# A change to a kernel

A Trainium2 kernel in Tile. Each change is traced through the code before it is run; then its result is given, and at the end why.

## The inputs

From the reference program:

~~~python
D_MODEL = 1024
BATCH = 1
SEQ = 512
DEPTH = 1
DEC_BATCH = 8
DEC_SEQ = 1
PAST_LEN = 4096
PAGE_SIZE = 128
D_CONV_A = D_MODEL
K_A = 3
EXPAND = 2
D_INNER = EXPAND * D_MODEL
HEAD_DIM = 64
N_HEADS = D_INNER // HEAD_DIM
N_GROUPS = 4
HEADS_PER_GROUP = N_HEADS // N_GROUPS
D_STATE = 128
K_B = 4
CHUNK = 128
D_XBC = D_INNER + 2 * N_GROUPS * D_STATE
D_FF = 4 * D_MODEL
EPS = 1e-6
_SECTION_WIDTHS = [D_CONV_A, D_CONV_A, D_CONV_A, D_INNER, D_XBC, N_HEADS, D_MODEL, D_MODEL]
SPLIT_POINTS = [int(v) for v in np.cumsum(_SECTION_WIDTHS)[:-1]]
D_IN_PROJ = int(sum(_SECTION_WIDTHS))
kernel_name = 'hybrid_shortconv_ssd_decoder_step'
_drawn_inputs = setup_inputs
def setup_inputs(seed: int = 0) -> dict:
    key = jax.random.key(seed)
    ks = jax.random.split(key, 32)
    f32 = jnp.float32
    def nrm(k, shape, scale):
        return jax.random.normal(k, shape, f32) * scale
    Ld = DEPTH
    dt0 = jnp.exp(jax.random.uniform(ks[10], (Ld, N_HEADS), f32, math.log(1e-3), math.log(1e-1)))
    return {
        'x_prompt': nrm(ks[0], (BATCH, SEQ, D_MODEL), 1.0),
        'x_sample': nrm(ks[1], (DEC_BATCH, DEC_SEQ, D_MODEL), 1.0),
        'c_prompt': nrm(ks[2], (BATCH, D_MODEL), 1.0),
        'c_sample': nrm(ks[3], (DEC_BATCH, D_MODEL), 1.0),
        'state_shortconv': nrm(ks[4], (Ld, DEC_BATCH, K_A - 1, D_CONV_A), 1.0),
        'state_ssm_conv': nrm(ks[5], (Ld, DEC_BATCH, K_B - 1, D_XBC), 1.0),
        'state_ssm': nrm(ks[6], (Ld, DEC_BATCH, N_HEADS, HEAD_DIM, D_STATE), 0.5),
        'w_ada': nrm(ks[7], (Ld, D_MODEL, 6 * D_MODEL), 0.5 * D_MODEL ** -0.5),
        'b_ada': nrm(ks[8], (Ld, 6 * D_MODEL), 0.02),
        'norm1_g': 1.0 + nrm(ks[9], (Ld, D_MODEL), 0.05),
        'w_in': nrm(ks[11], (Ld, D_MODEL, D_IN_PROJ), D_MODEL ** -0.5),
        'conv_a_w': nrm(ks[12], (Ld, K_A, D_CONV_A), K_A ** -0.5),
        'w_a_out': nrm(ks[13], (Ld, D_CONV_A, D_MODEL), D_CONV_A ** -0.5),
        'conv_b_w': nrm(ks[14], (Ld, K_B, D_XBC), K_B ** -0.5),
        'conv_b_b': nrm(ks[15], (Ld, D_XBC), 0.02),
        'dt_bias': dt0 + jnp.log(-jnp.expm1(-dt0)),
        'a_log': jnp.log(jax.random.uniform(ks[16], (Ld, N_HEADS), f32, 1.0, 16.0)),
        'd_skip': 1.0 + nrm(ks[17], (Ld, N_HEADS), 0.1),
        'ssm_norm_g': 1.0 + nrm(ks[18], (Ld, D_INNER), 0.05),
        'w_b_out': nrm(ks[19], (Ld, D_INNER, D_MODEL), D_INNER ** -0.5),
        'w_o': nrm(ks[20], (Ld, D_MODEL, D_MODEL), D_MODEL ** -0.5),
        'norm2_g': 1.0 + nrm(ks[21], (Ld, D_MODEL), 0.05),
        'w_mlp1': nrm(ks[22], (Ld, D_MODEL, D_FF), D_MODEL ** -0.5),
        'w_mlp2': nrm(ks[23], (Ld, D_FF, D_MODEL), D_FF ** -0.5),
        'norm_f_g': 1.0 + nrm(ks[24], (D_MODEL,), 0.05),
    }
def setup_inputs(seed=0):
    import zlib
    import numpy as np
    out = dict(_drawn_inputs(seed))
    spreads = {}
    factors = {'d_skip': 7.04, 'ssm_norm_g': 6.596, 'norm2_g': 3.544}
    for name, (base, spread) in spreads.items():
        noise = np.random.default_rng([zlib.crc32(name.encode()), seed]).standard_normal(out[name].shape)
        drawn = base * np.exp(spread * noise) if base else spread * noise
        out[name] = __import__('jax').numpy.asarray(drawn.astype(out[name].dtype))
    for name, factor in factors.items():
        out[name] = (out[name] * factor).astype(out[name].dtype)
    return out
~~~

## The kernel

This version passes the check below. Parts that the changes do not touch are left out, as marked.

~~~python
from contextlib import ExitStack
import concourse.bass as bass
import concourse.tile as tile
from concourse import mybir
from concourse._compat import with_exitstack
from concourse.masks import make_identity, make_upper_triangular
F32 = mybir.dt.float32
F32R = mybir.dt.float32r
BF16 = mybir.dt.bfloat16
AF = mybir.ActivationFunctionType
ALU = mybir.AluOpType
AX = mybir.AxisListType
PSUM = bass.MemoryType.PSUM
DRAM = bass.MemoryType.DRAM
P = 128
D = 1024
KT = D // P
NP = 512
NS = 8
T = NP + NS
TH = T // 2
PART = ((256, 520), (0, 256))
PART_C = ((2, 3, 4), (0, 1))
NC = NP // P
# ... lines 25 to 27 left out
SLOT = 530
NSLOT = 63
EPS = 1e-6
PLAN = {'silu': [5, 10],
# ... lines 32 to 34 left out
 'state': [15, 21],
# ... lines 36 to 38 left out
 'split': [3, 3],
 'evac': 0,
 'order': {'scan3': 2, 'scan2': 5, 'scan1': 5, 'scan_w': -2, 'scan_m': 5},
# ... lines 42 to 52 left out
 'scale': [22, 37, 45, 55],
# ... lines 54 to 60 left out
 'last': [0, 2]}
# ... lines 62 to 64 left out
def tile_hybrid_step(
    ctx: ExitStack,
    tc: tile.TileContext,
    x_prompt, x_sample, c_prompt, c_sample, state_shortconv, state_ssm_conv, state_ssm,
    w_ada, b_ada, norm1_g, w_in, conv_a_w, w_a_out, conv_b_w, conv_b_b, dt_bias, a_log,
    d_skip, ssm_norm_g, w_b_out, w_o, norm2_g, w_mlp1, w_mlp2, norm_f_g,
    y_prompt, y_sample, nsc_prompt, nbc_prompt, nss_prompt, nsc_sample, nbc_sample, nss_sample,
):
    nc = tc.nc
    x_prompt, x_sample = x_prompt[0], x_sample.rearrange("b l d -> (b l) d")
    w_ada, w_in, w_a_out, w_b_out = w_ada[0], w_in[0], w_a_out[0], w_b_out[0]
    w_o, w_mlp1, w_mlp2 = w_o[0], w_mlp1[0], w_mlp2[0]
    V, S, G, PE, SY = nc.vector, nc.scalar, nc.gpsimd, nc.tensor, nc.sync
    cp = ctx.enter_context(tc.tile_pool(name="cp", bufs=1))
    wp = ctx.enter_context(tc.tile_pool(name="wp", bufs=3))
    ap = ctx.enter_context(tc.tile_pool(name="ap", bufs=NSLOT))
    sp = ctx.enter_context(tc.tile_pool(name="sp", bufs=4))
    pp = ctx.enter_context(tc.tile_pool(name="pp", bufs=2, space=PSUM))
    dp = ctx.enter_context(tc.tile_pool(name="dp", bufs=1, space=DRAM))
    ctx.enter_context(tc.manual_schedule(engines={
        mybir.EngineType.PE, mybir.EngineType.Activation, mybir.EngineType.DVE, mybir.EngineType.SP,
        mybir.EngineType.Pool}))
    uid = [0]
    def nm(s):
        uid[0] += 1
        return f"{s}_{uid[0]}"
    def const(shape, name, dtype=F32):
        return cp.tile(shape, dtype, name=name, tag=name)
    def act(name, dtype=F32):
        return ap.tile([P, SLOT], dtype, name=nm(name), tag="act", bufs=NSLOT)
    def pre(name):
        return ap.tile([P, SLOT], F32, name=nm(name), tag="pre", bufs=3)
    def small(shape, name):
        return sp.tile(shape, F32, name=nm(name), tag="small", bufs=4)
    def aux(name):
        return pp.tile([P, 512], F32, name=nm(name), tag="aux", bufs=4)
    def mmtile(name):
        return pp.tile([P, 2, 512], F32, name=nm(name), tag="mm", bufs=2)
    def halves(ap_):
        return ap_.rearrange("p (h c) -> p h c", h=2)
    def chunks(ap_):
        return ap_.rearrange("p (c q) -> p c q", c=NC)
    def tt(out, in0, in1, op):
        V.tensor_tensor(out=out, in0=in0, in1=in1, op=op)
    def stt(out, in0, scalar, in1, op0=ALU.mult, op1=ALU.add):
        V.scalar_tensor_tensor(out=out, in0=in0, scalar=scalar, in1=in1, op0=op0, op1=op1)
    def ts_(out, in0, s1, s2=None, op0=ALU.mult, op1=ALU.add):
        if s2 is None:
            V.tensor_scalar(out=out, in0=in0, scalar1=s1, scalar2=None, op0=op0)
        else:
            V.tensor_scalar(out=out, in0=in0, scalar1=s1, scalar2=s2, op0=op0, op1=op1)
    def a_copy(out, in_, func=AF.Copy, **kw):
        S.activation(out=out, in_=in_, func=func, **kw)
    def mm(out, lhsT, rhs, start=True, stop=True):
        PE.matmul(out, lhsT=lhsT, rhs=rhs, start=start, stop=stop)
    xa = {}
    def load_xa(c, h):
        xa[c, h] = t = act("xa")
        src = x_prompt[c * P:(c + 1) * P] if c < NC else x_sample
# ... lines 124 to 132 stand in the diff
    make_identity(nc, ident)
    cT = const([P, KT, 32], "cT")
    ssq = const([P, 5, 2], "ssq")
    G.memset(cT, 0.0)
    G.memset(ssq, 1.0)
    pw0, pw1, pw2 = act("pw"), act("pw"), act("pw")
    p1, p2, sta, stb = pw0[:, 0:P], pw0[:, P:2 * P], pw2[:, 0:P], pw2[:, P:2 * P]
    r0 = 0
    P1 = {}
    for keys, src, n in ((("b_ada",), b_ada[0].rearrange("(n p) -> n p", p=P), 48),
                         (("n1",), norm1_g[0].rearrange("(n p) -> n p", p=P), 8),
                         (("cbb",), conv_b_b[0].rearrange("(n p) -> n p", p=P), 24),
# ... lines 145 to 147 left out
        G.dma_start(out=p1[r0:r0 + n * len(keys), :], in_=src)
        for key in keys:
            P1[key] = r0
            r0 += n
    G.dma_start(out=p2[0:96, :], in_=conv_b_w[0].rearrange("k (n p) -> (k n) p", p=P))
    ones = const([P, P], "ones")
    G.memset(ones, 1.0)
    tri = const([P, P], "tri")
    make_upper_triangular(nc, tri, val=1.0, diag=True)
    wdt = act("wdt")[:, 0:256].rearrange("p (k n) -> p k n", n=32)
    G.dma_start(out=wdt, in_=w_in[:, C_DT:C_DT + 32].rearrange("(k p) n -> p k n", p=P))
    bc_rows = state_ssm_conv[0].rearrange("b k (t p) -> (b k t) p", p=P)
    G.dma_start(out=pw1[:, 0:384].rearrange("r (g p) -> r g p", p=P),
                in_=bc_rows[0:384].rearrange("(g r) p -> r g p", r=P))
    G.dma_start(out=pw1[0:120, 384:512], in_=bc_rows[384:504])
    G.dma_start(out=stb[0:72, :], in_=bc_rows[504:576])
    G.dma_start(out=sta, in_=state_shortconv[0].rearrange("b k (t p) -> (b k t) p", p=P))
    bias_h = const([P, 32], "bias_h")
    G.dma_start(out=bias_h, in_=dt_bias.partition_broadcast(P).rearrange("q o h -> q (o h)"))
    alog_h = const([P, 32], "alog_h")
    G.dma_start(out=alog_h, in_=a_log.partition_broadcast(P).rearrange("q o h -> q (o h)"))
    dsk_h = const([P, 32], "dsk_h")
    G.dma_start(out=dsk_h, in_=d_skip.partition_broadcast(P).rearrange("q o h -> q (o h)"))
    dtt = const([P, 5, 32], "dtt")
    G.memset(dtt, 0.0)
    wd = [act("wd", F32R)[:, 0:512].rearrange("p (k n) -> p k n", n=P) for _ in range(2)]
    for i in range(2):
# ... lines 175 to 198 stand in the diff
            ps2 = aux("padt")
            PE.transpose(ps2[:, 0:P], ms, ident)
            view = ps2[:, 0:P].rearrange("p (j r) -> p j r", j=4)
            for i, prm in enumerate(prms):
                m = const([P, 2, 9], f"mod_{prm}_{blk}")
                tt(m, view[:, 2 * i:2 * i + 2, 0:9],
                   par("b_ada", 8 * prm + 2 * blk, 2).unsqueeze(2).to_broadcast([P, 2, 9]), ALU.add)
                if gkey and prm in (1, 4):
                    stt(m, m, 1.0, par(gkey, 2 * blk, 2).unsqueeze(2).to_broadcast([P, 2, 9]), ALU.add, ALU.mult)
                mod[prm, blk] = m
        return rest
    def mp(prm, k):
        return mod[prm, k // 2][:, k % 2, 0:1]
    def msm(prm, k):
        return mod[prm, k // 2][:, k % 2, 1:9]
    wins, tiles, splits, rests = [], {}, {}, []
    hooks, mid, end = {}, 1, 3
    mats = {"in": w_in, "a": w_a_out, "b": w_b_out, "o": w_o, "m1": w_mlp1, "m2": w_mlp2}
    def win(mat, r0, c0, i, xs, evac=None, first=True, last=True, n1=TH):
        wins.append(((mat, r0, c0), i, xs, evac, first, last, n1))
    def load_w(key):
        if key not in tiles:
            mat, r0, c0 = key
            t = wp.tile([P, KT, 256], F32, name=nm("wt"), tag="w", bufs=3)
            SY.dma_start(out=t, in_=mats[mat][r0:r0 + D, c0:c0 + 256].rearrange("(k p) n -> p k n", p=P))
            tiles[key] = t
    def split_w(n):
        key, i = wins[n][0:2]
        src = tiles[key][:, :, i * P:(i + 1) * P]
        hi = wp.tile([P, KT, P], F32R, name=nm("wh"), tag="wh", bufs=3)
        lo = wp.tile([P, KT, P], F32R, name=nm("wl"), tag="wl", bufs=3)
# ... lines 230 to 236 stand in the diff
    def product_part(ps, n, ks, h):
        hi, lo = splits[n]
        xs, first, last = wins[n][2](), *wins[n][4:6]
        c0, c1 = PART[h]
        for k in ks:
            xh, xl = xs[k]
            for i, (w_, x_) in enumerate(((hi, xh), (hi, xl), (lo, xh))):
                mm(ps[:, 0, 0:c1 - c0], w_[:, k, :], x_[:, c0:c1], first and k == 0 and i == 0,
                   last and k == KT - 1 and i == 2)
    def product(ps, n, ks):
        hi, lo = splits[n]
        xs, first, last, n1 = wins[n][2](), *wins[n][4:7]
        for k in ks:
            xh, xl = xs[k]
            for i, (w_, x_) in enumerate(((hi, xh), (hi, xl), (lo, xh))):
                for h in range(2):
# ... lines 253 to 258 stand in the diff
        a_copy(hi[:, 0:n], v[:, 0:n])
        tt(lo[:, 0:n], v[:, 0:n], hi.bitcast(F32)[:, 0:n], ALU.subtract)
        return hi, lo
# ... lines 262 to 269 stand in the diff
    bexp = const([P, NS, NPAIR], "bexp")
    cexp = const([P, NS, NPAIR], "cexp")
    szs = const([P, NPAIR, NS], "szs")
    mst = const([P, 10, KT], "mst")
    xbc, szt = {}, {}
    ct, btok, cbm = {}, {}, {}
    ys = [None] * NPAIR
    def xbc_evac(ps, w, t):
# ... lines 278 to 286 stand in the diff
        xbc[t] = cv
        def finish():
            stt(cv[:, NP:T], raw[:, NP:T], par2[:, 72 + t:73 + t], pb[:, t, :])
            a_copy(cv[:, 0:T], cv[:, 0:T], AF.Silu)
            if t < 16:
                V.tensor_copy(out=xs_all[:, :, t], in_=cv[:, NP:T])
            else:
                g, dst = t % 4, bexp if t < 20 else cexp
                V.tensor_copy(out=dst[:, :, 4 * g:4 * g + 4], in_=cv[:, NP:T].unsqueeze(2).to_broadcast([P, NS, 4]))
        if t < 16:
            e = t % 2
            for key, f, args in (("silu", finish, ()), ("tok", scan1, (t,)), ("state", scan2, (t,)), ("out", scan3, (t,))):
                at(PLAN[key][e], w - e, f, *args)
        else:
            at(PLAN["bc_silu"][w > 4], w, finish)
            if t >= 20:
                at(PLAN["bc"][w > 4], w, bc_group, t - 20)
    def bc_group(g):
        bt, ct_ = xbc.pop(16 + g), xbc.pop(20 + g)
        pt, pcb = aux("pbt"), aux("pcb")
        for c in range(NC):
            cs = slice(c * P, (c + 1) * P)
            PE.transpose(pt[:, cs], bt[:, cs], ident)
            mm(pcb[:, cs], bt[:, cs], ct_[:, cs])
# ... lines 311 to 314 left out
    def scan_w(j):
        st = scan[j] = {}
        pab = [aux("pab") for _ in range(2)]
        for h in range(2):
            mm(pab[h], selb[:, 2 * j + h:2 * j + h + 1].to_broadcast([96, P]), at3)
        e2 = st["e2"] = act("e2")
        segs = st["seg"] = [act("seg") for _ in range(2)]
        for h in range(2):
            hd, rows, sv = 2 * j + h, slice(64 * h, 64 * h + 64), chunks(segs[h][:, 0:NP])
            tt(sv, chunks(pab[h]), acs[:, :, hd:hd + 1].to_broadcast([P, NC, P]), ALU.subtract)
            G.affine_select(out=sv, in_=sv, pattern=[[0, NC], [1, P]], compare_op=ALU.is_ge, fill=-1e30,
# ... lines 326 to 332 left out
    def scan1(j):
        hv, xT_, st = slice(2 * j, 2 * j + 2), xbc[j], scan[j]
        ptx = aux("ptx")
        for c in range(NC):
            PE.transpose(ptx[:, c * P:(c + 1) * P], xT_[:, c * P:(c + 1) * P], ident)
        pv = ptx.rearrange("p (c h e) -> p c h e", c=NC, h=2)
        for key, f in (("xdec", dd), ("xdt", dtt)):
            st[key] = act(key)
            tt(st[key][:, 0:NP].rearrange("p (c h e) -> p c h e", c=NC, h=2), pv,
               f[:, 0:NC, hv].unsqueeze(3).to_broadcast([P, NC, 2, 64]), ALU.mult)
    def scan2(j):
        g, st = j // 4, scan[j]
        pst = aux("pst")
        for c in range(NC):
            cs = slice(c * P, (c + 1) * P)
            mm(pst[:, cs], btok[g][:, cs], st["xdec"][:, cs])
# ... lines 349 to 354 left out
    def scan3(j):
        g, st, xT_, sz = j // 4, scan.pop(j), xbc.pop(j), szt.pop(j)
        hc, e2 = st["hc"], st["e2"]
        pyd, pyo = aux("pyd"), aux("pyo")
        for c in range(NC):
            cs = slice(c * P, (c + 1) * P)
            for h in range(2):
                mm(pyd[64 * h:64 * h + 64, cs], st["xdt"][:, c * P + 64 * h:c * P + 64 * h + 64], st["seg"][h][:, cs])
        for c in range(1, NC):
            cs = slice(c * P, (c + 1) * P)
            mm(pyo[:, cs], hc[:, (c - 1) * P:c * P], ct[g][:, cs])
        PE.transpose(pyo[:, 0:P], hc[:, 3 * P:4 * P], ident)
# ... lines 367 to 369 left out
        hf = sp.tile([P, P], F32, name=nm("hf"), tag="hf", bufs=2)
        a_copy(hf, pyo[:, 0:P])
        tt(y[:, P:NP], y[:, P:NP], e2[:, 0:384], ALU.add)
        tt(y[:, 0:NP], y[:, 0:NP], sz[:, 0:NP], ALU.mult)
        ys[j] = y
        at(end, cur[0] + 1, lambda: SY.dma_start(
            out=nss_prompt[0, 0, 2 * j:2 * j + 2].rearrange("h p n -> (h p) n"), in_=hf))
    def z_evac(ps, w, j):
        t = act("sz")
        a_copy(halves(t[:, 0:T]), ps[:, :, 0:TH], AF.Silu)
        V.tensor_copy(out=szs[:, j, :], in_=t[:, NP:T])
        szt[j] = t
    cg, acv, ya, yah = {}, {}, {}, []
    def ac_evac(ps, w, k):
        cg[k] = act("cg")
        a_copy(halves(cg[k][:, 0:T]), ps[:, :, 0:TH])
    def ah_evac(ps, w, k):
        m, cv = act("m"), act("acv")
        tt(halves(m[:, 0:T]), ps[:, :, 0:TH], halves(cg.pop(k)[:, 0:T]), ALU.mult)
        acv[k] = cv
        def finish():
            a_copy(cv[:, 0:NP], m[:, 0:NP], AF.Copy, scale=par("ca2", k))
            for kk in (1, 0):
                stt(cv[:, 2 - kk:NP], m[:, 0:NP - 2 + kk], par(f"ca{kk}", k), cv[:, 2 - kk:NP])
            stt(cv[:, NP:T], m[:, NP:T], par("ca2", k), pa[:, k, :])
            V.tensor_copy(out=mst[:, :, k], in_=m[:, NP - 2:T])
        at(end, w + 1, finish)
    def ab_evac(ps, w, k):
        t = ya[k] = acv.pop(k)
        tt(halves(t[:, 0:T]), ps[:, :, 0:TH], halves(t[:, 0:T]), ALU.mult)
# ... lines 400 to 402 left out
    def sample_prep():
# ... lines 404 to 407 left out
        pq = aux("pq")
        for i, t in enumerate((xs_all, bexp, cexp)):
            PE.transpose(pq[:, i * P:(i + 1) * P], t.rearrange("p b j -> p (b j)"), ident)
        for h in range(2):
            ts_(smp["x"][:, h * 64:(h + 1) * 64], pq[:, h * 64:(h + 1) * 64], sdt[:, 0, h:h + 1])
        V.tensor_copy(out=smp["b"], in_=pq[:, P:2 * P])
        V.tensor_copy(out=smp["c"], in_=pq[:, 2 * P:3 * P])
    def sample_load(q):
        smp[q] = pre("hn")
        SY.dma_start(out=smp[q][:, 0:512], in_=st_in[:, q * 512:(q + 1) * 512])
# ... lines 418 to 424 left out
        V.tensor_reduce(out=smp["y"][:, 4 * q:4 * q + 4], in_=v3(t1), op=ALU.add, axis=AX.X)
# ... lines 426 to 435 left out
        V.tensor_reduce(out=ysq, in_=yq.rearrange("p b (g j) -> p g b j", g=4), op=ALU.add, axis=AX.X)
# ... lines 437 to 442 left out
        V.tensor_copy(out=stg[:, 0:88].rearrange("p (r t) -> p r t", t=8), in_=rst[:, :, t0:t0 + 8])
# ... lines 444 to 470 left out
        V.reciprocal(out=r, in_=r)
# ... lines 472 to 498 left out
        V.tensor_copy(out=out[:, NP:T], in_=prs[:, 0:NS])
    def add_square(acc, t, first, n=T):
# ... lines 501 to 530 left out
        SY.dma_start(out=gate[k][:, 0:T], in_=gscr[k])
# ... lines 532 to 546 left out
        V.tensor_copy(out=x_[:, NP:T], in_=t)
# ... lines 548 to 550 left out
        SY.dma_start(out=xrs[k][:, 0:T], in_=xscr[k])
    def wo_evac(ps, w, k):
        x_ = act("x2")
# ... lines 554 to 558 left out
        V.tensor_copy(out=v[:, T:T + 9], in_=mod[3, k // 2][:, k % 2, :])
# ... lines 560 to 571 left out
    def make_u2(k):
        us, v, hi = small([P, NS], "us"), act("v2"), act("hi", F32R)
        rb, x_ = sq2[1], x2[k]
# ... lines 575 to 582 left out
    def make_u2_lo(k):
        v, hi = u3[k]
        lo = act("lo", F32R)
        stt(lo[:, 0:NP], v[:, 0:NP], mp(3, k), hi.bitcast(F32)[:, 0:NP], ALU.add, ALU.subtract)
        G.tensor_tensor(out=lo[:, NP:T], in0=v[:, NP:T], in1=hi.bitcast(F32)[:, NP:T], op=ALU.subtract)
# ... lines 588 to 596 left out
        V.tensor_copy(out=sh, in_=ps[:, 1, TH:TH + 9])
# ... lines 598 to 601 left out
    def m1_square(r):
        hi, lo = act("hi", F32R), act("lo", F32R)
# ... lines 604 to 628 left out
    def last_evac(ps, h):
        o, (c0, c1) = KT - 1, PART[h]
        x_ = x2[o]
# ... lines 632 to 654 left out
    def finish_tile(o, cs=range(5)):
# ... lines 656 to 659 left out
        pt, pts = aux("pt"), aux("pts")
        for c in cs:
            if c < NC:
                PE.transpose(pt[:, c * P:(c + 1) * P], x2[o][:, c * P:(c + 1) * P], ident)
            else:
                PE.transpose(pts[0:NS, 0:P], x2[o][:, NP:T], ident)
        for c in cs:
            n = P if c < NC else NS
            src = pt[:, c * P:(c + 1) * P] if c < NC else pts[0:NS, 0:P]
            tt(yo[c][h][0:n, i * P:(i + 1) * P], src, gbc[h][0:n, i * P:(i + 1) * P], ALU.mult)
    u = []
    U = lambda: u
    def in_pair(c0, evac, *keys):
        for i in range(2):
            win("in", 0, c0, i, U, lambda ps, w, i=i: evac(ps, w, keys[i]))
# ... lines 675 to 677 left out
    for i in range(8):
        if i % 4 == 0:
            bc_pairs(i // 2)
        for e in range(2):
            at(PLAN["decay"][e], len(wins), scan_w, 2 * i + e)
            at(PLAN["mask"][e], len(wins), scan_m, 2 * i + e)
        in_pair(C_X + 256 * i, xbc_evac, 2 * i, 2 * i + 1)
        in_pair(C_Z + 256 * i, z_evac, 2 * i, 2 * i + 1)
    W_A = len(wins)
    for q in range(4):
        for c0, evac in ((C_C, ac_evac), (C_H, ah_evac), (C_B, ab_evac)):
            in_pair(c0 + 256 * q, evac, 2 * q, 2 * q + 1)
    W_GA = len(wins)
    for q in range(4):
        in_pair(C_GA + 256 * q, g_evac, 2 * q, 2 * q + 1)
    W_GB = len(wins)
    for q in range(4):
        in_pair(C_GB + 256 * q, g_evac, 8 + 2 * q, 9 + 2 * q)
    W_AO = len(wins)
    for k in range(KT):
        win("a", 0, 256 * (k // 2), k % 2, lambda: yah, lambda ps, w, k=k: ao_evac(ps, w, k))
    W_BO = len(wins)
    for k in range(KT):
        for a in range(2):
            win("b", D * a, 256 * (k // 2), k % 2, lambda a=a: yn[8 * a:8 * a + 8],
                (lambda ps, w, k=k: bo_evac(ps, w, k)) if a else None, a == 0, a == 1)
    W_WO = len(wins)
    for k in range(KT):
        win("o", 0, 256 * (k // 2), k % 2, lambda: mg, lambda ps, w, k=k: wo_evac(ps, w, k))
    W_M = len(wins)
    W_U3 = W_M + PLAN["u3"]
    for hf_ in range(2):
        for q in range(16):
            late = len(wins) >= W_U3
            win("m1", 0, 2048 * hf_ + 256 * (q // 2), q % 2, lambda v=u3 if late else u2: v, m1_evac,
                n1=TH if late else SLOT - TH)
        for k in range(KT):
            for a in range(2):
                win("m2", 2048 * hf_ + D * a, 256 * (k // 2), k % 2, lambda a=a, h=hf_: hm[16 * h + 8 * a:16 * h + 8 * a + 8],
                    (lambda ps, w, k=k, h=hf_: m2_evac(ps, w, k, h)) if a else None, a == 0, a == 1)
    NW = len(wins)
    def split_ya(k):
        yah.append(split(ya.pop(k)))
    ada_w = {}
    def ada_load(prms, k):
        ada_w[prms, k] = []
        for prm in prms:
            for i in range(2):
                t = act("wa")
                SY.dma_start(out=t[:, 0:512], in_=w_ada[k * P:(k + 1) * P, D * prm + 512 * i:D * prm + 512 * i + 512])
                ada_w[prms, k].append(t)
    def ada_step(prms, k):
        if k == 0:
            ada_w[prms] = aux("pada")
        ps = ada_w[prms]
        for j, t in enumerate(ada_w.pop((prms, k))):
            mm(ps[32 * j:32 * j + 32, :], cT[:, k, :], t[:, 0:512], k == 0, k == KT - 1)
        if k == KT - 1:
            ms = act("ms")
            a_copy(ms[:, 0:512], ps)
            at(mid, cur[0] + 1, ada_finish, prms, ms)
    def ada_finish(prms, ms):
        ps = aux("padt")
        for s4 in range(4):
            PE.transpose(ps[:, s4 * P:(s4 + 1) * P], ms[:, s4 * P:(s4 + 1) * P], ident)
        view = ps.rearrange("p (s j r) -> p j s r", s=4, j=4)
        for i, prm in enumerate(prms):
            m = const([P, KT, 9], f"mod_{prm}")
            tt(m.rearrange("p (j s) r -> p j s r", s=4), view[:, 2 * i:2 * i + 2, :, 0:9],
               par("b_ada", 8 * prm, 8).rearrange("p (j s) -> p j s", s=4).unsqueeze(3).to_broadcast([P, 2, 4, 9]),
               ALU.add)
            if prm == 4:
                stt(m, m, 1.0, par("n2", 0, 8).unsqueeze(2).to_broadcast([P, KT, 9]), ALU.add, ALU.mult)
            for b in range(4):
                mod[prm, b] = m[:, 2 * b:2 * b + 2, :]
    for d, prms in zip(PLAN["ada"], ((2, 4), (3, 5))):
        for k in range(KT):
            at(d + 4 * k - PLAN["ada_load"], W_A, ada_load, prms, k)
            at(d + 4 * k, W_A, ada_step, prms, k)
    at(PLAN["prep"], W_A, sample_prep)
    for q in range(32):
        at(PLAN["slice"] + 4 * q - PLAN["slice_load"], W_A, sample_load, q)
        at(PLAN["slice"] + 4 * q, W_A, sample_slice, q)
    at(PLAN["slice"] + 4 * 31 + 2, W_A, sample_out)
    for i in range(3):
        at(PLAN["rows"] + 8 * i, W_GA, conv_states, 8 * i)
    at(PLAN["rows_a"], W_GA, conv_states_a)
    for k in range(KT):
        at(PLAN["ya"] + 4 * k, W_GB, split_ya, k)
        at(end, W_AO + k - 2, load_gate, k)
        at(end, W_BO + 2 * k - 1, load_gate, 8 + k)
    for g in range(4):
        for i in range(2):
            at(PLAN["square"] + 8 * g + 4 * i, W_GA, norm_a, g, i)
            at(PLAN["scale"][g] + 4 * i, W_GB, norm_c, g, i)
        at(PLAN["spread"][g], W_GB, norm_b, g)
    at(PLAN["rstd"], W_GB, norm_r)
    for k in range(KT):
        at(end, W_WO - 2 + k, load_x, k)
    at(2, W_M, norm2_r)
    at(0, W_M + 1, norm2_b)
    for k in range(KT):
        at(PLAN["make_u2"] + 4 * k, W_M, make_u2, k)
        at(PLAN["make_u2"] + 4 * k + PLAN["lo_u2"], W_M, make_u2_lo, k)
    at(end, W_M + 4, load_g)
    cur = [0]
    firsts = {}
# ... lines 785 to 791 stand in the diff
            state["load"] += 1
    def splits_to(n, whole=True):
        while state["split"] < NW and state["split"] <= n:
            split_w(state["split"])
            state["split"] += 1
# ... lines 797 to 809 stand in the diff
        n = P if c < NC else NS
        a_copy(junk[0:n, 0:512], xa[c, h][0:n, 0:512], AF.Square, accum_out=ssq[0:n, c, h:h + 1])
# ... lines 812 to 818 stand in the diff
    xT = []
    def x_tile(k):
        px = aux("px")
        for c in range(NC):
            PE.transpose(px[:, c * P:(c + 1) * P], xa[c, k // 4][:, (k % 4) * P:(k % 4 + 1) * P], ident)
        xT.append(act("xT"))
        V.tensor_copy(out=xT[k][:, 0:NP], in_=px)
    par1 = const([P, P], "par1")
    par2 = const([P, 96], "par2")
    xss = const([P, KT, NS], "xss")
# ... lines 829 to 837 stand in the diff
                     ident[0:NS, 0:NS])
    V.tensor_copy(out=xss, in_=pxs[:, 0:KT * NS].rearrange("p (k n) -> p k n", n=NS))
    for k in range(4, 6):
        x_tile(k)
    def par(key, i, n=1):
        return par1[:, P1[key] + i:P1[key] + i + n]
    ssum = const([P, 5], "ssum")
    tt(ssum, ssq[:, :, 0], ssq[:, :, 1], ALU.add)
    rst1 = const([P, 5], "rst1")
    ts_(ssum, ssum, 1.0 / D, EPS)
    rstd_small(ssum, 5, rst1)
    for k in range(6, KT):
        x_tile(k)
    prb, prs = aux("prb"), aux("prs")
    for c in range(NC):
        mm(prb[:, c * P:(c + 1) * P], rst1[:, c:c + 1].to_broadcast([P, P]), ident)
    mm(prs[:, 0:NS], rst1[0:NS, 4:5].to_broadcast([NS, P]), ident[0:NS, 0:NS])
    rb1 = act("rb1")
    xns = const([P, KT, NS], "xns")
    V.tensor_copy(out=rb1[:, 0:NP], in_=prb)
    tt(xns, xss, prs[:, 0:NS].unsqueeze(1).to_broadcast([P, KT, NS]), ALU.mult)
    for k in range(KT):
        V.tensor_copy(out=xT[k][:, NP:T], in_=xss[:, k, :])
    sel = const([96, 32], "sel")
    selb = const([96, 32], "selb", BF16)
    for q in range(3):
        V.tensor_copy(out=sel[32 * q:32 * q + 32, :], in_=ident[32 * q:32 * q + 32, 32 * q:32 * q + 32])
    V.tensor_copy(out=selb, in_=sel)
    ppar = aux("ppar")
    PE.transpose(ppar[:, 0:P], p1, ident)
    PE.transpose(ppar[:, P:P + 96], p2[0:96, :], ident[0:96, 0:96])
    V.tensor_copy(out=par1, in_=ppar[:, 0:P])
    V.tensor_copy(out=par2, in_=ppar[:, P:P + 96])
    def make_u(b):
        us = small([P, 2, NS], "us")
        tt(us, xns[:, 2 * b:2 * b + 2, :], mod[1, b][:, :, 1:9], ALU.mult)
        tt(us, us, mod[0, b][:, :, 1:9], ALU.add)
        vs = []
        for i in range(2):
            k = 2 * b + i
            v, hi = act("v"), act("hi", F32R)
            stt(v[:, 0:NP], xT[k][:, 0:NP], mp(1, k), rb1[:, 0:NP], ALU.mult, ALU.mult)
            a_copy(hi[:, 0:NP], v[:, 0:NP], AF.Identity, bias=mp(0, k))
            a_copy(hi[:, NP:T], us[:, i, :])
            vs.append((v, hi))
        for i in range(2):
            v, hi = vs[i]
            lo = act("lo", F32R)
            stt(lo[:, 0:NP], v[:, 0:NP], mp(0, 2 * b + i), hi.bitcast(F32)[:, 0:NP], ALU.add, ALU.subtract)
            tt(lo[:, NP:T], us[:, i, :], hi.bitcast(F32)[:, NP:T], ALU.subtract)
            u.append((hi, lo))
    pb = const([P, NXB, NS], "pb")
    pa = const([P, KT, NS], "pa")
    def cached_rows():
        ps, ps1 = aux("pcs"), aux("pcs")
        for g in range(4):
            n = P if g < 3 else 120
            PE.transpose(ps[:, g * P:g * P + n], pw1[0:n, g * P:(g + 1) * P], ident[0:n, 0:n])
        PE.transpose(ps1[:, 0:72], stb[0:72, :], ident[0:72, 0:72])
        PE.transpose(ps1[:, P:2 * P], sta, ident)
        v7 = ps[:, 0:504].rearrange("p (b k t) -> p b k t", k=3, t=NXB)
        v1 = ps1[:, 0:72].rearrange("p (b k t) -> p b k t", b=1, k=3)
        va = ps1[:, P:2 * P].rearrange("p (b k t) -> p b k t", k=2, t=KT)
        pbv, pav = pb.rearrange("p t b -> p b t"), pa.rearrange("p t b -> p b t")
        tmp = act("pbt")[:, 0:NXB * NS].rearrange("p (b t) -> p b t", t=NXB)
        for k in range(3):
            w_ = par2[:, 24 * k:24 * k + 24].unsqueeze(1)
            dst = tmp if k else pbv
            tt(dst[:, 0:7, :], v7[:, :, k, :], w_.to_broadcast([P, 7, NXB]), ALU.mult)
            tt(dst[:, 7:8, :], v1[:, :, k, :], w_, ALU.mult)
            if k:
                tt(pbv, pbv, tmp, ALU.add)
        tt(pbv, pbv, par("cbb", 0, 24).unsqueeze(1).to_broadcast([P, NS, NXB]), ALU.add)
        tmp = tmp[:, :, 0:KT]
        for k in range(2):
# ... lines 913 to 957 stand in the diff
    NH = 160
    dtf = dtt.rearrange("p c h -> p (c h)")
    da = const([P, 5, 32], "da")
    acs = const([P, NC, 32], "acs")
    dd = const([P, NC, 32], "dd")
    cd = const([P, NC, 32], "cd")
    at3 = const([96, 512], "at3", BF16)
    sdt = const([P, 2, 2], "sdt")
    dsb = act("dsb")
    def dt_a():
        for h in range(2):
            a_copy(dsb[0:64, h * TH:(h + 1) * TH], pdt[h][0:64, 0:TH])
    def dt_b():
        pdd = aux("pdd")
        for c in range(5):
            n = P if c < NC else NS
            mm(pdd[0:n, c * 32:(c + 1) * 32], dsb[0:64, c * P:c * P + n], sel[0:64, :])
        tt(dtt[:, 0:NC, :], pdd[:, 0:P].rearrange("p (c h) -> p c h", h=32),
           bias_h.unsqueeze(1).to_broadcast([P, NC, 32]), ALU.add)
        tt(dtt[0:NS, NC, :], pdd[0:NS, P:NH], bias_h[0:NS, :], ALU.add)
# ... lines 978 to 982 left out
        a_copy(e_, e_, AF.Exp, scale=-1.0)
        a_copy(na, alog_h, AF.Exp)
        ts_(s_, e_, 1.0, 2.0)
        V.reciprocal(out=s_, in_=s_)
        ts_(na, na, -1.0)
        gt = G.tensor_tensor
        gt(out=s_, in0=s_, in1=e_, op=ALU.mult)
        gt(out=q_, in0=s_, in1=s_, op=ALU.mult)
        G.tensor_scalar(out=e_, in0=q_, scalar1=2.0 / 17, scalar2=2.0 / 15, op0=ALU.mult, op1=ALU.add)
        for d in (13, 11, 9, 7, 5, 3, 1):
            gt(out=e_, in0=e_, in1=q_, op=ALU.mult)
            G.tensor_scalar(out=e_, in0=e_, scalar1=2.0 / d, scalar2=None, op0=ALU.add)
        gt(out=e_, in0=e_, in1=s_, op=ALU.mult)
    def dt_b2():
        na, e_ = smp.pop("na"), smp.pop("e")
        stt(dtf, dtf, 0.0, e_, ALU.max, ALU.add)
        tt(da, dtt, na.unsqueeze(1).to_broadcast([P, 5, 32]), ALU.mult)
        da3 = act("da3")[:, 0:384].rearrange("p (c r h) -> p c r h", r=3, h=32)
        V.tensor_copy(out=da3, in_=da[:, 0:NC, :].unsqueeze(2).to_broadcast([P, NC, 3, 32]))
        smp["da3"] = da3
        dscr = dp.tile([2, NS, 32], F32, name="dscr", tag="dscr")
        SY.dma_start(out=dscr[0], in_=dtt[0:NS, NC, :])
        SY.dma_start(out=dscr[1], in_=da[0:NS, NC, :])
        for i in range(2):
            SY.dma_start(out=sdt[:, i, :], in_=dscr[i].rearrange("b (j h) -> (b j) h", h=2))
    def dt_c():
        pac, pat3 = aux("pac"), aux("pat3")
        da_ = da[:, 0:NC, :].rearrange("p c h -> p (c h)")
        mm(pac[:, 0:P], tri, da_)
        mm(pac[:, P:2 * P], ones, da_)
        da3 = smp.pop("da3")
        for c in range(NC):
            mm(pat3[0:96, c * P:(c + 1) * P], da3[:, c].rearrange("p r h -> p (r h)"), tri)
        acf, ddf = acs.rearrange("p c h -> p (c h)"), dd.rearrange("p c h -> p (c h)")
        a_copy(acf, pac[:, 0:P])
        tt(ddf, pac[:, P:2 * P], acf, ALU.subtract)
        a_copy(ddf, ddf, AF.Exp)
        tt(ddf, ddf, dtf[:, 0:P], ALU.mult)
        a_copy(cd.rearrange("p c h -> p (c h)"), pac[:, P:2 * P], AF.Exp)
        a0, a1 = (act("a3")[0:96, 0:512] for _ in range(2))
        b0, b1 = (ap.tile([96, 512], BF16, name=nm("b3"), tag="act", bufs=NSLOT) for _ in range(2))
        a_copy(b0, pat3[0:96, :])
        tt(a0, pat3[0:96, :], b0, ALU.subtract)
        a_copy(b1, a0)
        tt(a1, a0, b1, ALU.subtract)
        V.tensor_copy(out=at3[0:32, :], in_=b0[0:32, :])
        V.tensor_copy(out=at3[32:64, :], in_=b1[32:64, :])
# ... lines 1030 to 1041 stand in the diff
        for q in range(4):
            if q == (1 if n == W_M + 1 else PLAN["evac" if early else "evac2"]) and wins[n - 1][3]:
                wins[n - 1][3](ps_of.pop(n - 1), n - 1)
            if q in PLAN["split" if early else "split2"]:
                splits_to(n + 2, q == PLAN["split" if early else "split2"][1])
# ... lines 1047 to 1054 stand in the diff
    for h in range(2):
        ps = mmtile("ps")
        for q in range(4):
            n = NW - 2 + q // 2
            product_part(ps, n, range(4 * (q % 2), 4 * (q % 2) + 4), h)
            run(NW - 2 + h, q)
            if h and q == PLAN["last"][0]:
                finish_tile(KT - 1, PART_C[0])
                last_rstd(0)
            if h and q == PLAN["last"][1]:
                last_out(0)
        last_evac(ps, h)
# ... lines 1067 to 1069 left out
_INS = ['x_prompt', 'x_sample', 'c_prompt', 'c_sample', 'state_shortconv', 'state_ssm_conv', 'state_ssm',
        'w_ada', 'b_ada', 'norm1_g', 'w_in', 'conv_a_w', 'w_a_out', 'conv_b_w', 'conv_b_b', 'dt_bias', 'a_log',
# ... lines 1072 to 1075 left out
def kernel(**inputs):
# ... lines 1077 to 1082 left out
    arrays, args = {}, []
    for name in _INS:
        a = _np.ascontiguousarray(inputs[name])
        arrays[f"in_{name}_dram"] = a
        args.append(nc.dram_tensor(f"in_{name}_dram", a.shape, _mybir.dt.from_np(a.dtype), kind="ExternalInput").ap())
    for i, (shape, dtype) in enumerate(_OUTS):
        dt = _mybir.dt.from_np(_np.dtype(dtype))
        args.append(nc.dram_tensor(f"out_{i}_dram", shape, dt, kind="ExternalOutput").ap())
    with _tile.TileContext(nc) as tc:
        tile_hybrid_step(tc, *args)
    r = _run(nc, [arrays], core_ids=[0])
    return tuple(r.results[0][f"out_{i}_dram"] for i in range(len(_OUTS)))
~~~

## The check

Each version is built for the chip and then run in the instruction-level simulator with its race detector on. The run must end, and the outputs must be finite and agree with the reference within bounds. A version can fail by a data race, a semaphore race, a deadlock, NaN or inf, wrong values, a read of memory that it has not written, or a refusal by the build. The simulator fills memory that was never written with NaN and refuses most reads of bytes that still belong to an earlier tile. Tile gives a tile its slot at its first write; tiles of one tag take their slots in the order in which the code first writes them, while other ready work may be reordered; a deadlock over slots is found when the kernel is built.

## Change 1, to the kernel above

~~~diff
--- before.py
+++ after.py
@@ -124,9 +124,9 @@
         SY.dma_start(out=t[0:P if c < NC else NS, 0:512], in_=src[:, h * 512:(h + 1) * 512])
     for c in range(2):
         load_xa(c, 0)
-    cl = wp.tile([P, KT, 256], F32, name="cl", tag="w", bufs=3).rearrange("p k n -> p (k n)")
-    SY.dma_start(out=cl[0:1, 0:D], in_=c_prompt)
-    SY.dma_start(out=cl[1:9, 0:D], in_=c_sample)
+    cl = act("cl")[0:18, 0:512]
+    SY.dma_start(out=cl[0:2, :], in_=c_prompt.rearrange("r (h n) -> (r h) n", h=2))
+    SY.dma_start(out=cl[2:18, :], in_=c_sample.rearrange("r (h n) -> (r h) n", h=2))
     for c, h in ((2, 0), (3, 0), (4, 0), (4, 1), (0, 1), (1, 1), (2, 1), (3, 1)):
         load_xa(c, h)
     ident = const([P, P], "ident")
@@ -175,24 +175,20 @@
         G.memset(wd[i].bitcast(F32), 0.0)
     mod = {}
     def load_ada(prms, blk):
-        out = []
-        for prm in prms:
-            c0 = D * prm + 256 * blk
-            for i in range(2):
-                half = []
-                for kh in range(2):
-                    t = act("wa")
-                    v = t[:, 0:512].rearrange("p (k n) -> p k n", n=P)
-                    SY.dma_start(out=v, in_=w_ada[512 * kh:512 * kh + 512, c0 + i * P:c0 + (i + 1) * P]
-                                 .rearrange("(k p) n -> p k n", p=P))
-                    half.append(v)
-                out.append(half)
+        out = {}
+        for kq in range(4):
+            for prm in prms:
+                c0 = D * prm + 256 * blk
+                v = out[prm, kq] = act("wa")[:, 0:512].rearrange("p (k n) -> p k n", n=256)
+                SY.dma_start(out=v, in_=w_ada[256 * kq:256 * kq + 256, c0:c0 + 256]
+                             .rearrange("(k p) n -> p k n", p=P))
         return out
     def ada_block(wt, prms, blk, gkey=None):
         ps = aux("pada")
         for k in range(KT):
             for j in range(4):
-                mm(ps[32 * j:32 * j + 32, 0:P], cT[:, k, :], wt[j][k // 4][:, k % 4, :], k == 0, k == KT - 1)
+                w_ = wt[prms[j // 2], k // 2][:, k % 2, (j % 2) * P:(j % 2 + 1) * P]
+                mm(ps[32 * j:32 * j + 32, 0:P], cT[:, k, :], w_, k == 0, k == KT - 1)
         ms = sp.tile([P, P], F32, name=nm("ms"), tag="ms", bufs=2)
         a_copy(ms, ps[:, 0:P])
         def rest():
@@ -230,7 +226,7 @@
         a_copy(hi, src)
         splits[n] = (hi, lo)
         def rest():
-            (G if n < 3 else V).tensor_tensor(out=lo, in0=src, in1=hi.bitcast(F32), op=ALU.subtract)
+            tt(lo, src, hi.bitcast(F32), ALU.subtract)
         rests.append(rest)
     def half(ps, h):
         return ps[h] if isinstance(ps, list) else ps[:, h, :]
@@ -253,6 +249,33 @@
                     nh = n1 if h else TH
                     mm(half(ps, h)[:, 0:nh], w_[:, k, :], x_[:, h * TH:h * TH + nh],
                        first and k == 0 and i == 0, last and k == KT - 1 and i == 2)
+    parts, spilled = {}, {}
+    def load_half(pair, kh):
+        key = wins[2 * pair][0]
+        mat, r0, c0 = key
+        if key not in tiles:
+            tiles[key] = wp.tile([P, KT, 256], F32, name=nm("wt"), tag="w", bufs=3)
+        SY.dma_start(out=tiles[key][:, 4 * kh:4 * kh + 4, :],
+                     in_=mats[mat][r0 + 512 * kh:r0 + 512 * kh + 512, c0:c0 + 256].rearrange("(k p) n -> p k n", p=P))
+    def split_half(n, kh):
+        key, i = wins[n][0:2]
+        src = tiles[key][:, 4 * kh:4 * kh + 4, i * P:(i + 1) * P]
+        hi, lo = (act(x, F32R)[:, 0:512].rearrange("p (k n) -> p k n", n=P) for x in ("hh", "hl"))
+        a_copy(hi, src)
+        tt(lo, src, hi.bitcast(F32), ALU.subtract)
+        parts[n, kh] = hi, lo
+    def product_half(ps, n, ks, first, last):
+        xs = wins[n][2]()
+        for k in ks:
+            hi, lo = parts[n, k // 4]
+            xh, xl = xs[k]
+            for i, (w_, x_) in enumerate(((hi, xh), (hi, xl), (lo, xh))):
+                for h in range(2):
+                    mm(half(ps, h)[:, 0:TH], w_[:, k % 4, :], x_[:, h * TH:(h + 1) * TH],
+                       k == first and i == 0, k == last and i == 2)
+    def spill(ps, n):
+        spilled[n] = act("spl")
+        a_copy(halves(spilled[n][:, 0:T]), ps[:, :, 0:TH])
     def split(v, n=T):
         hi = act("hi", F32R)
         lo = act("lo", F32R)
@@ -262,8 +285,8 @@
     def at(q, w, fn, *args):
         hooks.setdefault(4 * w + q, []).append((fn, args))
     def run(w, q):
-        while 4 * w + q in hooks:
-            for fn, args in sorted(hooks.pop(4 * w + q), key=lambda h: PLAN["order"].get(h[0].__name__, 0)):
+        while hooks and min(hooks) <= 4 * w + q:
+            for fn, args in sorted(hooks.pop(min(hooks)), key=lambda h: PLAN["order"].get(h[0].__name__, 0)):
                 fn(*args)
     rst = const([P, 11, NXB], "rst")
     xs_all = const([P, NS, NPAIR], "xs_all")
@@ -278,9 +301,15 @@
         raw, cv = act("raw"), act("cv")
         views = ([(halves(raw[:, 0:T]), halves(cv[:, 0:T]), ps[:, :, 0:TH])] if not isinstance(ps, list) else
                  [(raw[:, h * TH:(h + 1) * TH], cv[:, h * TH:(h + 1) * TH], ps[h][:, 0:TH]) for h in range(2)])
-        for r_, c_, p_ in views:
-            a_copy(r_, p_)
-            a_copy(c_, p_, AF.Identity, scale=par2[:, 72 + t:73 + t], bias=par("cbb", t))
+        sp_ = spilled.pop(w, None)
+        for h, (r_, c_, p_) in enumerate(views):
+            if sp_ is None:
+                a_copy(r_, p_)
+                a_copy(c_, p_, AF.Identity, scale=par2[:, 72 + t:73 + t], bias=par("cbb", t))
+            else:
+                tt(r_, p_, sp_[:, h * TH:(h + 1) * TH], ALU.add)
+        if sp_ is not None:
+            a_copy(cv[:, 0:T], raw[:, 0:T], AF.Identity, scale=par2[:, 72 + t:73 + t], bias=par("cbb", t))
         for k in (2, 1, 0):
             stt(cv[:, 3 - k:NP], raw[:, 0:NP - 3 + k], par2[:, 24 * k + t:24 * k + t + 1], cv[:, 3 - k:NP])
         V.tensor_copy(out=rst[:, :, t], in_=raw[:, NP - 3:T])
@@ -785,7 +814,7 @@
     for n, wn in enumerate(wins):
         firsts.setdefault(wn[0], n)
     load_order = sorted(firsts, key=lambda k: firsts[k])
-    state = {"load": 0, "split": 0}
+    state = {"load": 3, "split": 6}
     def loads_to(n):
         while state["load"] < len(load_order) and firsts[load_order[state["load"]]] <= n:
             load_w(load_order[state["load"]])
@@ -797,13 +826,16 @@
         while whole and rests:
             rests.pop(0)()
     A1 = (0, 1)
-    loads_to(0)
+    load_half(0, 0)
     ada_w[A1, 0] = load_ada(A1, 0)
     ada_w[A1, 1] = load_ada(A1, 1)
-    loads_to(2)
-    for b in (2, 3):
-        ada_w[A1, b] = load_ada(A1, b)
-    loads_to(4)
+    load_half(1, 0)
+    load_half(2, 0)
+    ada_w[A1, 2] = load_ada(A1, 2)
+    load_half(0, 1)
+    ada_w[A1, 3] = load_ada(A1, 3)
+    load_half(1, 1)
+    load_half(2, 1)
     dmy = const([P, 1], "dmy")
     junk = pre("junk")
     def x_square(c, h):
@@ -812,7 +844,7 @@
     a_copy(dmy, ident[:, 0:1], AF.Silu)
     for c in range(2):
         x_square(c, 0)
-    a_copy(cl[0:9, 0:D], cl[0:9, 0:D], AF.Silu)
+    a_copy(cl, cl, AF.Silu)
     a_copy(dmy, ident[:, 0:1], AF.Sqrt)
     for c, h in ((2, 0), (3, 0), (4, 0), (4, 1), (0, 1), (1, 1), (2, 1), (3, 1)):
         x_square(c, h)
@@ -829,9 +861,10 @@
     for k in range(4):
         x_tile(k)
     pc = aux("pc")
-    for k in range(KT):
-        PE.transpose(pc[:, k * 32:k * 32 + 9], cl[0:9, k * P:(k + 1) * P], ident[0:9, 0:9])
-    V.tensor_copy(out=cT[:, :, 0:9], in_=pc[:, 0:256].rearrange("p (k r) -> p k r", r=32)[:, :, 0:9])
+    for k in range(4):
+        PE.transpose(pc[:, k * 32:k * 32 + 18], cl[:, k * P:(k + 1) * P], ident[0:18, 0:18])
+    V.tensor_copy(out=cT[:, :, 0:9].rearrange("p (h k) r -> p k r h", h=2),
+                  in_=pc[:, 0:P].rearrange("p (k x) -> p k x", x=32)[:, :, 0:18].rearrange("p k (r h) -> p k r h", h=2))
     pxs = aux("pxs")
     for k in range(KT):
         PE.transpose(pxs[:, k * NS:(k + 1) * NS], xa[4, k // 4][0:NS, (k % 4) * P:(k % 4 + 1) * P],
@@ -913,45 +946,69 @@
             tt(tmp if k else pav, va[:, :, k, :], par(f"ca{k}", 0, 8).unsqueeze(1).to_broadcast([P, NS, KT]), ALU.mult)
         tt(pav, pav, tmp, ALU.add)
     xscr = dp.tile([KT, P, T], F32, name="xscr", tag="xscr")
-    start_ps = [mmtile("ps"), mmtile("ps"), [aux("ps") for _ in range(2)]]
-    def start_product(n, b):
-        product(start_ps[n], n, (2 * b, 2 * b + 1))
-    def start_u(b, n):
-        splits_to(n)
-        ada_block(ada_w.pop((A1, b)), A1, b, "n1")()
-        make_u(b)
     def keep_warm(n):
         pw = aux("pw")
         for _ in range(n):
             mm(pw[:, 0:P], ident, ident)
-    start_u(0, 1)
+    def ada_now(b):
+        return ada_block(ada_w.pop((A1, b)), A1, b, "n1")
+    ps_of = {}
+    for n in range(2):
+        split_half(n, 0)
+    ada_now(0)()
+    make_u(0)
     keep_warm(8)
     for n in range(2):
-        start_product(n, 0)
-    start_u(1, 2)
-    start_product(2, 0)
+        ps_of[n] = mmtile("ps")
+        product_half(ps_of[n], n, (0, 1), 0, 3)
+    cached_rows()
+    ada_now(1)()
+    make_u(1)
+    for n in (2, 3):
+        split_half(n, 0)
     for n in range(2):
-        start_product(n, 1)
-    start_u(2, 2)
-    start_product(2, 1)
-    start_u(3, 2)
-    cached_rows()
-    for n in range(3):
-        start_product(n, 2)
-    for n in range(3):
-        start_product(n, 3)
-    for k in range(KT):
+        product_half(ps_of[n], n, (2, 3), 0, 3)
+        spill(ps_of.pop(n), n)
+    for n in (4, 5):
+        split_half(n, 0)
+    ps_of[2] = mmtile("ps")
+    product_half(ps_of[2], 2, range(4), 0, 3)
+    spill(ps_of.pop(2), 2)
+    rest2 = ada_now(2)
+    ps_of[3] = mmtile("ps")
+    product_half(ps_of[3], 3, (0, 1), 0, 3)
+    rest2()
+    make_u(2)
+    product_half(ps_of[3], 3, (2, 3), 0, 3)
+    spill(ps_of.pop(3), 3)
+    ps_of[4] = mmtile("ps")
+    product_half(ps_of[4], 4, range(4), 0, 7)
+    rest3 = ada_now(3)
+    ps_of[5] = mmtile("ps")
+    product_half(ps_of[5], 5, (0, 1), 0, 7)
+    rest3()
+    make_u(3)
+    for n in range(2):
+        split_half(n, 1)
+    product_half(ps_of[5], 5, (2, 3), 0, 7)
+    loads_to(6)
+    for k in range(4):
         SY.dma_start(out=xscr[k], in_=xT[k][:, 0:T])
-    for i in range(2):
-        src = wdt[:, 4 * i:4 * i + 4, :]
-        a_copy(wd[i][:, :, 0:32], src)
-        tt(wd[i][:, :, 32:64], src, wd[i].bitcast(F32)[:, :, 0:32], ALU.subtract)
-    pdt = [aux("pdt") for _ in range(2)]
-    for k in range(KT):
+    loads_to(8)
+    for k in range(4, KT):
+        SY.dma_start(out=xscr[k], in_=xT[k][:, 0:T])
+    pdt = []
+    def dt_product():
         for i in range(2):
-            for h in range(2):
-                mm(pdt[h][:, 0:TH], wd[k // 4][:, k % 4, :], u[k][i][:, h * TH:(h + 1) * TH],
-                   k == 0 and i == 0, k == KT - 1 and i == 1)
+            src = wdt[:, 4 * i:4 * i + 4, :]
+            a_copy(wd[i][:, :, 0:32], src)
+            tt(wd[i][:, :, 32:64], src, wd[i].bitcast(F32)[:, :, 0:32], ALU.subtract)
+        pdt.extend(aux("pdt") for _ in range(2))
+        for k in range(KT):
+            for i in range(2):
+                for h in range(2):
+                    mm(pdt[h][:, 0:TH], wd[k // 4][:, k % 4, :], u[k][i][:, h * TH:(h + 1) * TH],
+                       k == 0 and i == 0, k == KT - 1 and i == 1)
     dcol = const([P, NPAIR], "dcol")
     V.tensor_copy(out=dcol[0:64, :], in_=dsk_h[0:64, 0:32:2])
     V.tensor_copy(out=dcol[64:P, :], in_=dsk_h[64:P, 1:32:2])
@@ -1030,12 +1087,33 @@
         V.tensor_copy(out=at3[64:96, :], in_=a1[64:96, :])
     for q, f in zip(PLAN["dt"], (dt_b, dt_b2, dt_c)):
         at(q, 3, f)
-    ps_of = dict(enumerate(start_ps))
     for n in range(2):
+        ps_of[n] = [aux("ps") for _ in range(2)]
+        product_half(ps_of[n], n, (4, 5), 4, 7)
+    for n in range(2):
+        product_half(ps_of[n], n, (6, 7), 4, 7)
+        split_half(2 + n, 1)
+        cur[0] = n
         wins[n][3](ps_of.pop(n), n)
-        splits_to(3 + n)
+    dt_product()
     dt_a()
-    for n in range(3, NW - 2):
+    for n in range(2, 6):
+        cur[0] = n
+        if n == 2:
+            ps_of[n] = [aux("ps") for _ in range(2)]
+        first = 4 if n < 4 else 0
+        for q in (2, 3):
+            if q == 2 and n < 4:
+                split_half(n + 2, 1)
+            if q == 2 and n >= 4:
+                splits_to(n + 2)
+            if n == 3 and q == 2:
+                ps_of[n] = [aux("ps") for _ in range(2)]
+            product_half(ps_of[n], n, (2 * q, 2 * q + 1), first, 7)
+            if q == 2 and n > 2:
+                wins[n - 1][3](ps_of.pop(n - 1), n - 1)
+            run(n, q)
+    for n in range(6, NW - 2):
         cur[0] = n
         loads_to(n + 6)
         early = n < 40
@@ -1047,8 +1125,7 @@
             if q == 0:
                 ps_of[n] = mmtile("ps") if wins[n][4] else ps_of.pop(n - 1)
             product(ps_of[n], n, (2 * q, 2 * q + 1))
-            for w in ([2, 3] if n == 3 and q == mid else [1, 2, 3] if n == 3 and q == end else [n]):
-                run(w, q)
+            run(n, q)
     cur[0] = NW - 2
     splits_to(NW - 1)
     wins[NW - 3][3](ps_of.pop(NW - 3), NW - 3)
~~~

### Trace

1. The hunks, in order.
   - `cl` moves from tag "w" to an `act` slot as 18 rows of 512.
   - `load_ada` and `ada_block` hold [2, 256] pieces keyed `(prm, kq)`.
   - The `split_w` residual always runs on the Vector engine.
   - New `load_half`, `split_half`, `product_half` and `spill` use tags "w" and "act".
   - `run` drains every hook key up to the current one.
   - `xbc_evac` adds a spilled partial sum.
   - `state` starts at load 3, split 6, and the early loads come as halves.
   - The SiLU and transposes of `cl` take the new layout.
   - The start sequence is rewritten. `dt_product` becomes a function, and windows 0 to 5 get their own loops.

2. Layout of `cl`. `c_prompt.rearrange("r (h n) -> (r h) n", h=2)` fills rows 0 and 1. `c_sample` fills rows 2 to 17. Row 2r+h therefore holds columns 512h to 512h+511 of row r, for r = 0..8. Transpose k writes `pc[:, k * 32:k * 32 + 18]`, so column 32k+2r+h on partition p holds feature 512h+128k+p. The copy sends it to `cT[:, 4h+k, r]`, whose feature is 128(4h+k)+p, which is the same number. Only 18 of each 32 columns are read, and all 18 are written. Both operands have three free dims, as the `p c h e` operands elsewhere do. The identity slice is 18 by 18, matching the 18 input partitions. Columns 9 to 31 of `cT` keep `G.memset(cT, 0.0)`.

3. Ada weights. For k=5, j=3: `wt[1, 2][:, 1, 128:256]`. Piece kq=2 starts at row 512, its k%2=1 gives rows 640 to 767, which is tile 5. Column half 1 of prm 1 is what j=3 carried before. k=0, j=0 and k=7, j=3 give pieces (0,0) and (1,3), both loaded. The count stays at 8 tiles per block.

4. Half weights. `load_half(p, kh)` writes k planes 4kh..4kh+3 from rows 512kh onward. `split_half(n, kh)` reads just those planes. Window n uses pair n//2, and both halves of pairs 0, 1 and 2 are loaded before any split. `product_half` takes `parts[n, k // 4]` and plane `k % 4`, so k=6 gives part 1, plane 2, which is row 768. The operands are F32R on both sides, and lo is the difference from `hi.bitcast(F32)`, as in `split_w`.

5. Do accumulation flags survive the splitting?
   - Windows 0 to 3 first run k=0..3 with start at k=0 and stop at k=3. `spill` then copies both halves out.
   - The second part uses `first` = 4 and `last` = 7 in fresh banks.
   - Windows 4 and 5 start at k=0 in `mmtile`s. In the later loop `first = 4 if n < 4 else 0` yields 0 for them, so k=4..7 never starts again and accumulation continues.
   - Each half occupies its own bank, so no other group's start clears its bits; the Trainium skill's PSUM page ties that clearing to the bank and the quadrants written.

6. Are u tiles present when used? u gets entries 0,1 from `make_u(0)`, 2,3 from `make_u(1)`, 4..7 from `make_u(2)` and `make_u(3)`. Windows 0 and 1 use (0,1) after the first and (2,3) after the second. Windows 2 to 5 use at most k=3 before `make_u(3)`. k=4 to 7 begin only after all four. `rest2()` and `rest3()` run before their `make_u`, so `mod[0, b]` and `mod[1, b]` exist.

7. PSUM tags. "mm" has 2 tiles of two banks: 0 and 1, both spilled; then 2, spilled; 3, spilled; then 4 and 5 held. "aux" has 4. Windows 0 and 1 take all four together, and no other aux tile is written until evacuation 0. Evacuations 0 and 1 free them before `dt_product` takes two, and `dt_a` reads those before window 2 takes two. At n=3, q=2, window 3 takes two while window 2 still holds two. That is exactly four. Evacuation 2 then precedes `run(3, 2)`, leaving two for hooks such as `dt_b` (`pdd`). Window 4's mm tile is evacuated at n=5, and window 5's at n=6, q=0, before window 6 asks.

8. Tag "w", 3 slots. Pairs 0, 1 and 2 fill it. `loads_to(6)` takes pair 3, needing pair 0, whose last reads are `split_half(0, 1)` and `split_half(1, 1)`, written earlier. `loads_to(8)` takes pair 4, needing pair 1, whose last reads, `split_half(2, 1)` and `split_half(3, 1)`, are written later. Does this close a cycle? The SP queue stalls there, with the stores of `xT[4..7]` behind it. Those splits need the pair 1 halves (loaded earlier), products 0 and 1 (u and parts ready) and act slots. None needs the stalled stores unless act slots run out, which step 9 counts.

9. Act tiles live, in code order. xa 10, `cl` 1, pw 3, wdt 1, wd 2 make 17; ada adds 32, for 49. `x_tile(0..3)` reaches at most 53, the peak of this stretch; the first four xa then go. After the eight xT, `rb1` and the release of `p1`/`p2`: pw1, pw2, wdt, wd 2, ada 32, xT 8, rb1 = 46. Two split halves give 50, block 0's ada leaves 42, `make_u` peaks at 48. Later blocks each free 8 and add 4 u tiles plus splits. At `loads_to(6)`: u 16, wdt and wd 3, spills 4, halves 4, xT 8 = 35. If xT 4..7 stay, `raw`, `cv` and the four split tiles of windows 2 and 3 keep it far below 63. The stall in step 8 therefore ends at `split_half(3, 1)`.

10. Evacuation with spill. `wins[n][3](ps_of.pop(n), n)` passes w=n, the key of `spilled`. Windows 0 to 3 arrive as lists, so each view is [P, 260] against `sp_[:, h * TH:(h + 1) * TH]`; one input is PSUM, one SBUF. `cv` then comes from the whole `raw`, before the taps update it. Windows 4 and 5 are not in `spilled` and keep the three-dim view. `par2` and `pb` are written earlier, the latter by `cached_rows()`, which follows par1, par2 and the pw copies.

11. Hooks. Could the late evacuations skip or reorder one? Window 4 evacuates at key 22 and registers SiLU at 16+5=21. The old `run` would miss it at key 22, but the new `min(hooks) <= 4 * w + q` runs it at once. Window 5 evacuates at key 24, its SiLU is at 16+10=26. Lower keys run first, and insertion order holds on equal keys apart from `order`. `dt_b` onward carry keys of 12 or more and `dt_a` comes before the loop. PLAN's bc, decay and dt values are left out, so those exact slots cannot be stated.

12. Handover. split starts at 6; n=4 splits 6, n=5 splits 7, and pair 3 is loaded. At n=6, `loads_to(12)` and split 8 find pair 4 loaded. `pdt.extend` fills the list that `dt_a` reads. The removed `wd` writes all return inside `dt_product`, before its matmuls. xscr stores keep all eight tiles.

13. Weighing. No failure follows from a printed line. The riskiest point is the pair 4 load stalling SP ahead of the `xT` stores. It closes because `split_half(2 + n, 1)` needs nothing behind it on SP and act slots are ample. The next is the four-bank aux moment at n=3, closed by evacuation 2 preceding `run`. Unseen PLAN values leave a small doubt. The forecast is a pass.

Verdict before the run: it passes the check (chance of passing: 85 in 100).

### Result

The version passed the check. It also gave the right result on a Trainium2 chip.

## Why change 1 passed

A near version deadlocked:

~~~text
DeadlockException: Deadlock detected!
Tile pc_61_271 (needed by I-272, InstMatmult from kernel.py::865) is waiting for a slot of tag 'aux' of pool 'pp' (bufs=4); all of that tag's slots are held by px_53_243, px_55_250, px_57_257, px_59_264.
Tile wt_35_188 (needed by I-189, InstDMACopy from kernel.py::258) is waiting for a slot of tag 'w' of pool 'wp' (bufs=3); all of that tag's slots are held by cl_78, wt_17_152, wt_34_186.
If the tiles on a line above must be live at the same time, raise bufs= for their tag or give some of them another tag.
  line 1167, in kernel: with _tile.TileContext(nc) as tc:
~~~

From that version to this one:

~~~diff
--- before.py
+++ after.py
@@ -125,7 +125,7 @@
     for c in range(2):
         load_xa(c, 0)
-    cl = wp.tile([P, KT, 256], F32, name="cl", tag="w", bufs=3).rearrange("p k n -> p (k n)")
-    SY.dma_start(out=cl[0:1, 0:D], in_=c_prompt)
-    SY.dma_start(out=cl[1:9, 0:D], in_=c_sample)
+    cl = act("cl")[0:18, 0:512]
+    SY.dma_start(out=cl[0:2, :], in_=c_prompt.rearrange("r (h n) -> (r h) n", h=2))
+    SY.dma_start(out=cl[2:18, :], in_=c_sample.rearrange("r (h n) -> (r h) n", h=2))
     for c, h in ((2, 0), (3, 0), (4, 0), (4, 1), (0, 1), (1, 1), (2, 1), (3, 1)):
         load_xa(c, h)
@@ -845,5 +845,5 @@
     for c in range(2):
         x_square(c, 0)
-    a_copy(cl[0:9, 0:D], cl[0:9, 0:D], AF.Silu)
+    a_copy(cl, cl, AF.Silu)
     a_copy(dmy, ident[:, 0:1], AF.Sqrt)
     for c, h in ((2, 0), (3, 0), (4, 0), (4, 1), (0, 1), (1, 1), (2, 1), (3, 1)):
@@ -862,7 +862,8 @@
         x_tile(k)
     pc = aux("pc")
-    for k in range(KT):
-        PE.transpose(pc[:, k * 32:k * 32 + 9], cl[0:9, k * P:(k + 1) * P], ident[0:9, 0:9])
-    V.tensor_copy(out=cT[:, :, 0:9], in_=pc[:, 0:256].rearrange("p (k r) -> p k r", r=32)[:, :, 0:9])
+    for k in range(4):
+        PE.transpose(pc[:, k * 32:k * 32 + 18], cl[:, k * P:(k + 1) * P], ident[0:18, 0:18])
+    V.tensor_copy(out=cT[:, :, 0:9].rearrange("p (h k) r -> p k r h", h=2),
+                  in_=pc[:, 0:P].rearrange("p (k x) -> p k x", x=32)[:, :, 0:18].rearrange("p k (r h) -> p k r h", h=2))
     pxs = aux("pxs")
     for k in range(KT):
~~~

The risk is `load_half(2, 0)`: SP issues it before `load_ada(A1, 2)` and `load_ada(A1, 3)`. Pairs 0, 1 and 2 need all three "w" slots, so nothing else may hold one. `cl = act("cl")[0:18, 0:512]` keeps that true.

The near version left `cl` in tag "w". Its message has wt_35 waiting with cl_78, wt_17 and wt_34 holding the slots. wt_35 is pair 2: names 18 to 33 are the 16 ada tiles of blocks 0 and 1. `cl` is released only after its transposes into pc_61, and pc_61 waits for one of four px tiles.

The message does not print the last link. Likely it is this: each px needs its copy into `xT`, an act tile. Act tiles are first written in code order, a rule stated with the check, and the 16 ada tiles of blocks 2 and 3 precede `xT` but sit behind wt_35 on SP. Slot count is not the cause, since at most 52 of 63 act slots are needed there.

With `cl` in act, all three weight tiles get slots at once, SP reaches the ada loads, and `xT`, px and pc follow. The kernel before the change also held `cl` in "w". There pair 2 was loaded by `loads_to(4)`, after all four ada blocks, so its wait blocked no act tile that is first written before `xT`.

The trace in hindsight. The forecast was right. Step 8 decided it, by counting three "w" slots for pairs 0, 1 and 2, which holds because step 1 noted that `cl` left the tag. It did not ask what a fourth holder would do at `load_half(2, 0)`, and step 13 named the pair 4 load as riskiest instead. Step 9's 46 and 35 recount correctly, and its 53 holds as an upper bound. Its 48 is an upper bound that counts all six tiles of `make_u(0)` at once; in code order the first `v` is last read before the second `lo` is written, so 47 are needed. But step 9 treats act slots as a quantity and does not follow first-write order, the likely link in the near version. The pass settles, for the build and simulator, the pair 4 stall and the four-tile aux moment. Step 11 rested partly on left-out PLAN values, as it said.

To carry over. When weight loads move ahead of other loads on one in-order DMA queue, count every holder of their pool tag and check whether the holder's release depends on a tile whose first write, or an earlier one of its tag, sits behind the waiting load.
